# A change to a kernel

A Trainium2 kernel in Tile. Each change is traced through the code before it is run; then its result is given, and at the end why.

## The inputs

From the reference program:

~~~python
D_MODEL = 1024
BATCH = 1
SEQ = 2048
DEPTH = 1
CHUNK = 64
N_HEADS_TOTAL = 16
HEAD_DIM = D_MODEL // N_HEADS_TOTAL
N_HEADS_A = 4
LEFT_CHUNKS = 8
BAND = (LEFT_CHUNKS + 1) * CHUNK
MAX_REL = 128
N_HEADS_B = 4
Q_BLOCK = 128
N_HEADS_C = 8
DECAY_LORA = D_MODEL // 16
AAA_LORA = D_MODEL // 16
GATE_LORA = D_MODEL // 8
WIDTH_A = N_HEADS_A * HEAD_DIM
WIDTH_B = N_HEADS_B * HEAD_DIM
WIDTH_C = N_HEADS_C * HEAD_DIM
MIX_WIDTH = WIDTH_A + WIDTH_B + WIDTH_C
COLS_A = 3 * WIDTH_A
COLS_B = 3 * WIDTH_B + N_HEADS_B
COLS_C = 3 * WIDTH_C + DECAY_LORA + AAA_LORA + GATE_LORA
IN_COLS = COLS_A + COLS_B + COLS_C
C_SPLITS = [int(s) for s in np.cumsum([WIDTH_C, WIDTH_C, WIDTH_C, DECAY_LORA, AAA_LORA])]
D_FF = ((8 * D_MODEL // 3 + 127) // 128) * 128
CONV_W = 3
RMS_EPS = 1e-6
LNX_EPS = 64e-5
NEG_INF = -1e30
kernel_name = "hybrid_chunked_fox_rwkv7_convglu"
_drawn_inputs = setup_inputs
def setup_inputs(seed: int = 0) -> dict:
    key = jax.random.key(seed)
    ks = iter(jax.random.split(key, 32))
    nrm = lambda shape, s: jax.random.normal(next(ks), shape, jnp.float32) * s
    L = DEPTH
    return {
        "x": jax.random.normal(next(ks), (BATCH, SEQ, D_MODEL), jnp.float32),
        "mix_norm_g": 1.0 + nrm((L, D_MODEL), 0.02),
        "w_in": nrm((L, D_MODEL, IN_COLS), D_MODEL ** -0.5),
        "q_norm_a": 1.0 + nrm((L, HEAD_DIM), 0.02),
        "k_norm_a": 1.0 + nrm((L, HEAD_DIM), 0.02),
        "rel_bias": nrm((L, N_HEADS_A, 2 * MAX_REL + 1), 0.5),
        "q_norm_b": 1.0 + nrm((L, HEAD_DIM), 0.02),
        "k_norm_b": 1.0 + nrm((L, HEAD_DIM), 0.02),
        "forget_bias": 3.0 + nrm((L, N_HEADS_B), 0.5),
        "shift_mu": jax.random.uniform(next(ks), (L, COLS_C), jnp.float32),
        "w0": -2.0 + nrm((L, WIDTH_C), 0.5),
        "w2": nrm((L, DECAY_LORA, WIDTH_C), 0.5 * DECAY_LORA ** -0.5),
        "a0": nrm((L, WIDTH_C), 0.1),
        "a2": nrm((L, AAA_LORA, WIDTH_C), AAA_LORA ** -0.5),
        "g2": nrm((L, GATE_LORA, WIDTH_C), GATE_LORA ** -0.5),
        "k_k": 0.85 + nrm((L, N_HEADS_C, HEAD_DIM), 0.05),
        "k_a": 1.0 + nrm((L, N_HEADS_C, HEAD_DIM), 0.05),
        "r_k": nrm((L, N_HEADS_C, HEAD_DIM), 0.1),
        "lnx_g": 1.0 + nrm((L, WIDTH_C), 0.02),
        "lnx_b": nrm((L, WIDTH_C), 0.02),
        "w_out": nrm((L, MIX_WIDTH, D_MODEL), MIX_WIDTH ** -0.5),
        "ffn_norm_g": 1.0 + nrm((L, D_MODEL), 0.02),
        "w_up": nrm((L, D_MODEL, 2 * D_FF), D_MODEL ** -0.5),
        "conv_w": nrm((L, CONV_W, D_FF), CONV_W ** -0.5),
        "conv_b": nrm((L, D_FF), 0.02),
        "w_down": nrm((L, D_FF, D_MODEL), D_FF ** -0.5),
    }
def setup_inputs(seed=0):
    import zlib
    import numpy as np
    out = dict(_drawn_inputs(seed))
    spreads = {}
    factors = {'mix_norm_g': 3.333,
     'q_norm_a': 8.0,
     'k_norm_a': 8.0,
     'rel_bias': 3.243,
     'q_norm_b': 8.0,
     'k_norm_b': 8.0,
     'w2': 2.832,
     'a0': 3.545,
     'k_k': 7.831,
     'lnx_g': 8.0,
     'lnx_b': 7.6,
     'ffn_norm_g': 3.843,
     'conv_b': 5.876}
    for name, (base, spread) in spreads.items():
        noise = np.random.default_rng([zlib.crc32(name.encode()), seed]).standard_normal(out[name].shape)
        drawn = base * np.exp(spread * noise) if base else spread * noise
        out[name] = __import__('jax').numpy.asarray(drawn.astype(out[name].dtype))
    for name, factor in factors.items():
        out[name] = (out[name] * factor).astype(out[name].dtype)
    return out
~~~

## The kernel

This version passes the check below. Parts that the changes do not touch are left out, as marked.

~~~python
import collections
import functools
import itertools
import math
from contextlib import ExitStack
import concourse.bass as bass
import concourse.tile as tile
from concourse import mybir
from concourse._compat import with_exitstack
F32 = mybir.dt.float32
F32R = mybir.dt.float32r
BF16 = mybir.dt.bfloat16
AF = mybir.ActivationFunctionType
ALU = mybir.AluOpType
AX = mybir.AxisListType
PSUM = bass.MemoryType.PSUM
DRAM = bass.MemoryType.DRAM
P = 128
SEQ = 2048
DM = 1024
KT = DM // P
TB = 512
V = lambda nc: nc.vector
G_ = lambda nc: nc.gpsimd
LEV = {'acc': G_, 'w': G_, 'kka': V, 'kf': V, 'rk': V, 'n': V, 'l': V}
NEED = (8, 8, 8, 8, 8, 8, 8, 32)
AHEAD = 3
XG = 4
BUFS = {"fr": 8, "bk": 8, "bp": 4, "fl": 5, "wraw": 3, "wspl": 2, "xt": 4, "pr": 6, "st": 4, "raw": 3, "yh": 5, "xr": 3, "tmp": 5, "wu": 3, "s4": 4, "hid": 4, "x4": 4, "vv": 1}
PACE = 1
BL = ((0, 344), (688, 340), (1368, 340))
HN = 344
OUT = (1024, 2048)
NB = SEQ // TB
DFF = 2816
NF = DFF // P
CHUNK = 64
LN_EPS = 64e-5
RMS_EPS = 1e-6
DECAY = math.exp(-0.5)
NEG = -1e30
CB = 1540
PP = {}
_n = 0
for _name, _w in (
    ("mix_g", 8), ("ffn_g", 8), ("mu", 14), ("w0", 4), ("a0", 4), ("k_k", 4), ("k_a", 4),
    ("r_k", 4), ("lnx_g", 4), ("lnx_b", 4), ("qk_g", 4), ("rel0", 4), ("conv_w", 66), ("conv_b", 22),
    ("fb", 1),
):
    PP[_name] = (_n, _n + _w)
    _n += _w
NPP = _n
CC = {}
_n = 0
for _name, _w in (("ident", 128), ("ones", 128), ("blk", 128), ("ident2", 64), ("m12", 256)):
    CC[_name] = (_n, _n + _w)
    _n += _w
NCC = _n
EXT = 767
EXTT = 383
@with_exitstack
def trunk_kernel(ctx: ExitStack, tc: tile.TileContext, xT, w_in, pp, cst, cau, rel, relr, w2, a2, g2, w_out, w_up, w_down, out, dbg=None):
    nc = tc.nc
    dbg = dbg or {}
    mm = nc.tensor.matmul
    def f(ap):
        return ap.bitcast(F32)
    nc.scalar.preload_act_table_set("natural_log_exp_and_others")
    const = ctx.enter_context(tc.tile_pool(name="const", bufs=1))
    dram = ctx.enter_context(tc.tile_pool(name="dram", bufs=1, space=DRAM))
    pps = const.tile([P, NPP], F32, name="pps")
    csts = const.tile([P, 256], F32, name="csts")
    def par(name, i=0):
        a = PP[name][0] + i
        return pps[:, a : a + 1]
    def cn(name):
        a, b = CC[name]
        return csts[:, a:b] if b <= 256 else cst1[:, a - 256 : b - 256]
    ident = cn("ident")
    eps = const.tile([P, 4], F32, name="eps")
# ... lines 81 to 85 left out
    qkD = dram.tile([8, 2, P, SEQ], F32, name="qkD")
    vD = dram.tile([2, SEQ, 256], F32, name="vD")
    ckD = dram.tile([4, 2, SEQ], F32, name="ckD")
    yD = dram.tile([DM, SEQ], F32, name="yD")
    x2D = dram.tile([DM, SEQ], F32, name="x2D")
    extD = dram.tile([4, P, EXT], F32, name="extD")
    exttD = dram.tile([4, P, EXTT], F32, name="exttD")
    def split(hi, lo, src, hi_eng=None, lo_eng=None):
        (hi_eng or nc.scalar).copy(hi, src) if (hi_eng or nc.scalar) is nc.scalar else hi_eng.tensor_copy(out=hi, in_=src)
        (lo_eng or nc.vector).tensor_tensor(lo, src, f(hi), op=ALU.subtract)
    p1 = ExitStack()
    hTp = p1.enter_context(tc.tile_pool(name="hTp", bufs=1))
    xtp = p1.enter_context(tc.tile_pool(name="xtp", bufs=1))
    ws = p1.enter_context(tc.tile_pool(name="ws", bufs=1))
    wl = p1.enter_context(tc.tile_pool(name="wl", bufs=1))
    flp = p1.enter_context(tc.tile_pool(name="flp", bufs=BUFS["fl"]))
    sp = p1.enter_context(tc.tile_pool(name="sp", bufs=4))
    t2k = p1.enter_context(tc.tile_pool(name="t2k", bufs=1))
    c1 = p1.enter_context(tc.tile_pool(name="c1", bufs=1))
    lzp = p1.enter_context(tc.tile_pool(name="lzp", bufs=2))
    qd = p1.enter_context(tc.tile_pool(name="qd", bufs=2))
    scr = p1.enter_context(tc.tile_pool(name="scr", bufs=2, space=DRAM))
    ps_f = p1.enter_context(tc.tile_pool(name="ps_f", bufs=2, space=PSUM))
    ps_mm = p1.enter_context(tc.tile_pool(name="ps_mm", bufs=3, space=PSUM))
    ps_b = p1.enter_context(tc.tile_pool(name="ps_b", bufs=2, space=PSUM))
    ps_z = p1.enter_context(tc.tile_pool(name="ps_z", bufs=1, space=PSUM))
    def t512(name, tag, dt=F32):
        return (flp if tag == "fl" else t2k).tile([P, TB], dt, name=name, tag=tag, bufs=BUFS[tag])
    x0 = [t512("x0", "fr") for kt in range(KT)]
    for kt in range(KT):
        nc.sync.dma_start(out=x0[kt], in_=xT[kt * P : (kt + 1) * P, 0:TB])
    nc.sync.dma_start(out=pps, in_=pp)
    nc.sync.dma_start(out=csts, in_=cst[:, 0:256])
    cst1 = c1.tile([P, NCC - 256], F32, name="cst1")
    nc.sync.dma_start(out=cst1, in_=cst[:, 256:NCC])
    omu = c1.tile([P, 14], F32, name="omu")
    mu0 = PP["mu"][0]
    nc.vector.tensor_scalar(omu, pps[:, mu0 : mu0 + 14], -1.0, 1.0, op0=ALU.mult, op1=ALU.add)
    nwa = c1.tile([P, 8], F32, name="nwa")
    w00 = PP["w0"][0]
    nc.vector.tensor_scalar(nwa, pps[:, w00 : w00 + 8], -1.0, None, op0=ALU.mult)
    oka = c1.tile([P, 4], F32, name="oka")
    ka0 = PP["k_a"][0]
    nc.vector.tensor_scalar(oka, pps[:, ka0 : ka0 + 4], -1.0, 1.0, op0=ALU.mult, op1=ALU.add)
    qkg = c1.tile([P, 4], F32, name="qkg")
    qg0 = PP["qk_g"][0]
# ... lines 132 to 134 left out
    carry = c1.tile([P, 14], F32, name="carry")
    nc.vector.memset(carry, 0.0)
    ccar = c1.tile([4, 1], F32, name="ccar")
    nc.vector.memset(ccar, 0.0)
    smask = c1.tile([P, TB], F32, name="smask")
# ... lines 140 to 142 left out
    wa = c1.tile([P, TB], F32, name="wa")
    gg = c1.tile([P, TB], F32, name="gg")
# ... lines 145 to 147 left out
    one32 = c1.tile([P, 8, 32], F32, name="one32")
# ... lines 149 to 151 left out
    NR = 2
    KRs, DTs, NOs = [], [], []
    for r in range(NR):
        KR = c1.tile([P, 2, 8, 64], F32, name=f"KR{r}")
        DT = c1.tile([P, 8, P], F32, name=f"DT{r}")
        nc.gpsimd.memset(DT, 0.0)
        NO = c1.tile([P, 8, P], F32, name=f"NO{r}")
        nc.gpsimd.memset(NO, 0.0)
        KRs.append(KR), DTs.append(DT), NOs.append(NO)
    Ss = []
    for i in range(4):
        S = c1.tile([P, P], F32, name=f"S{i}")
        nc.vector.memset(S, 0.0)
        Ss.append(S)
    def load_w(src, n, lo_eng=None):
        w = src.shape[-1]
        raw = wl.tile([P, n, 1040 // n], F32, name="wraw", tag="wraw", bufs=BUFS["wraw"])
        nc.sync.dma_start(out=raw[:, :, 0:w], in_=src.rearrange("(k p) c -> p k c", p=P))
        hi, lo = (ws.tile([P, n, 1040 // n], F32R, name=m, tag=m, bufs=BUFS["wspl"]) for m in ("whi", "wlo"))
        split(hi[:, :, 0:w], lo[:, :, 0:w], raw[:, :, 0:w], None, lo_eng or LEV['w'](nc))
        return hi, lo
    def project(hT, c0):
        hi, lo = load_w(w_in[:, c0 : c0 + P], KT)
        ps = ps_mm.tile([P, TB], F32, name="mm")
        for kt in range(KT):
            mm(ps, hi[:, kt, 0:P], hT[kt][:, 0, :], start=(kt == 0), stop=False)
            mm(ps, hi[:, kt, 0:P], hT[kt][:, 1, :], start=False, stop=False)
            mm(ps, lo[:, kt, 0:P], hT[kt][:, 0, :], start=False, stop=(kt == KT - 1))
            yield 3
        return ps
    def mixed(hT, j, name, m=None):
        ps = yield from project(hT, CB + j * P)
        m = m or t512(name, "fr")
        nc.scalar.activation(m, ps, AF.Identity, scale=omu[:, j : j + 1])
        mu = par("mu", j)
        nc.vector.scalar_tensor_tensor(m[:, 1:TB], ps[:, 0 : TB - 1], mu, m[:, 1:TB], op0=ALU.mult, op1=ALU.add)
        nc.vector.scalar_tensor_tensor(
            m[:, 0:1], carry[:, j : j + 1], mu, m[:, 0:1], op0=ALU.mult, op1=ALU.add
        )
        nc.vector.tensor_copy(out=carry[:, j : j + 1], in_=ps[:, TB - 1 : TB])
        return m
    def sigmoid(dst, src, bias, scale, rows=slice(0, P)):
        nc.scalar.activation(dst, src, AF.Exp, scale=scale, bias=bias)
        nc.scalar.activation(dst, dst, AF.Ln, bias=one[rows])
        nc.scalar.activation(dst, dst, AF.Exp, scale=-1.0)
    def prepare(b, xs):
        acc = t512("acc", "fl")
        def load(kt):
            if b == 0:
                return x0[kt]
            xt = xtp.tile([P, TB], F32, name="xt", bufs=BUFS["xt"])
            nc.sync.dma_start(out=xt, in_=xT[kt * P : (kt + 1) * P, b * TB : (b + 1) * TB])
            return xt
        for kt in range(KT):
            sq = t512("sq", "fl") if kt else acc
            nc.scalar.activation(sq, load(kt), AF.Square)
            if kt:
                LEV['acc'](nc).tensor_tensor(acc, acc, sq, op=ALU.add)
        yield 12
        ps = ps_mm.tile([P, TB], F32, name="mm")
        mm(ps, cn("ones"), acc, start=True, stop=True)
        rsb = xtp.tile([P, TB], F32, name="rsb")
        nc.scalar.activation(rsb, ps, AF.Ln, scale=1.0 / DM, bias=eps[:, 0:1])
        nc.scalar.activation(rsb, rsb, AF.Exp, scale=-0.5)
        def normed(kt):
            xt = load(kt)
            nc.vector.scalar_tensor_tensor(xt, xt, par("mix_g", kt), rsb, op0=ALU.mult, op1=ALU.mult)
            return xt
        n = BUFS["xt"] if b else KT
        xs.extend([normed(kt) for kt in range(n)] + [functools.partial(normed, kt) for kt in range(n, KT)])
    def block_in(xs):
        hT = []
        for kt, xt in enumerate(xs):
            xt = xt() if callable(xt) else xt
            h = hTp.tile([P, 2, TB], F32R, name=f"hT{kt}")
            split(h[:, 0, :], h[:, 1, :], xt, None, LEV['l'](nc))
            hT.append(h)
        return hT
    def lora_in(hT, res):
        lwa = yield from mixed(hT, 12, "lwa", t2k.tile([P, TB], F32, name="lwa", tag="lwa", bufs=1))
        m = lwa[0:64, :]
        sigmoid(m, m, 0.0, -2.0, slice(0, 64))
        nc.scalar.activation(m, m, AF.Identity, scale=2.0, bias=eps[0:64, 3:4])
        lg = yield from mixed(hT, 13, "lg", t2k.tile([P, TB], F32, name="lg", tag="lgs", bufs=2))
        sigmoid(lg, lg, 0.0, -1.0)
        res.update(lwa=lwa, lg=lg)
    def lora(w, lo, i, rows, pool=ps_mm, name="mm"):
        ps = pool.tile([P, TB], F32, name=name)
        mm(ps, w[rows, i * P : (i + 1) * P], lo[rows, :], start=True, stop=True)
        return ps
    def rwkv_front(b, i, hT, lo, res):
        ring = (b * 4 + i) % NR
        KR, DT, NO = KRs[ring], DTs[ring], NOs[ring]
# ... lines 245 to 247 left out
        yield 8
        cum = t512("sigw", "fr")
        sigmoid(cum, wps, nwa[:, i : i + 1], -1.0)
        L = cum
        nc.vector.tensor_tensor_scan(L, smask, cum, 0.0, op0=ALU.mult, op1=ALU.add)
        E = t2k.tile([P, 8, 65], F32, name="E", tag="E", bufs=1)
        nc.gpsimd.memset(E[:, :, 0:1], 1.0)
        nc.scalar.activation(E[:, :, 1:65], L.rearrange("p (c t) -> p c t", t=64), AF.Exp, scale=-DECAY)
        Ei = L
        nc.scalar.activation(Ei, L, AF.Exp, scale=DECAY)
        a = t512("a", "fr")
        sigmoid(a, aps, nwa[:, 4 + i : 5 + i], -1.0)
        k = yield from mixed(hT, 4 + i, "k")
        sq = t512("sq", "fr")
        nc.scalar.activation(sq, k, AF.Square, scale=par("k_k", i))
        r = yield from mixed(hT, i, "r")
        sps = ps_mm.tile([P, TB], F32, name="mm")
        mm(sps, cn("blk"), sq, start=True, stop=True)
        yield 4
        rn = t512("rn", "fr")
        nc.vector.tensor_scalar(rn, sps, 1e-24, None, op0=ALU.max)
        nc.scalar.activation(rn, rn, AF.Ln)
        nc.scalar.activation(rn, rn, AF.Exp, scale=-0.5)
        kk = rn
        nc.vector.scalar_tensor_tensor(kk, k, par("k_k", i), rn, op0=ALU.mult, op1=ALU.mult)
        kka = t512("kka", "fr")
        LEV['kka'](nc).tensor_tensor(kka, kk, a, op=ALU.mult)
        kf = a
        nc.vector.tensor_scalar(a, a, par("k_a", i), oka[:, i : i + 1], op0=ALU.mult, op1=ALU.add)
        LEV['kf'](nc).tensor_tensor(kf, a, k, op=ALU.mult)
        AK = t2k.tile([P, 4, 4, 64], F32, name="AK", tag="AK", bufs=1)
# ... lines 279 to 285 left out
        EC = sp.tile([P, 2, 8], F32, name="EC")
        nc.vector.tensor_copy(out=EC[64:128, 0, :], in_=E[0:64, :, 64])
        nc.vector.tensor_copy(out=EC[64:128, 1, :], in_=E[64:128, :, 64])
        v = t2k.tile([P, TB], F32, name="v", tag="v", bufs=2)
        yield from mixed(hT, 8 + i, "v", v)
        LZ = lzp.tile([P, 4, 2, 2, 3, 64], F32, name="LZ")
        for pp_ in range(0, 4, 2):
            for hp in range(2):
                ps = ps_f.tile([P, 2, 2, P], F32, name="rw")
                rows = slice(hp * 64, hp * 64 + 64)
                for a_ in range(2):
                    for c in range(2):
                        pr = pp_ + a_
                        mm(ps[:, a_, c, :], AK[rows, pr, 2 * c : 2 * c + 2, :], KR[rows, 0:2, pr * 2 + c, :], start=True, stop=True)
                nc.vector.tensor_tensor(
                    LZ[:, pp_ : pp_ + 2, hp, :, 0:2, :].rearrange("p a c s t -> p a c (s t)"),
# ... lines 302 to 306 left out
            ps = ps_f.tile([P, 2, 2, 2, 64], F32, name="rw")
# ... lines 308 to 317 left out
        nD = scr.tile([32, 32, 32], F32, name="nD")
# ... lines 319 to 326 left out
        NT = qd.tile([P, 32, 32], F32, name="NT", bufs=1)
        T = qd.tile([P, 8, 32], F32, name="T", bufs=1)
# ... lines 329 to 334 left out
        tm = qd.tile([P, 80], F32, name="tm", bufs=1)
# ... lines 336 to 342 left out
        iD = scr.tile([32, 32, 32], F32, name="iD")
# ... lines 344 to 350 left out
        bps = ps_mm.tile([P, TB], F32, name="mm")
# ... lines 352 to 355 left out
        bD = scr.tile([P, TB], F32, name="bD")
        nc.sync.dma_start(out=bD, in_=bv)
        res.update(b=b, i=i, lg=lg, KR=KR, DT=DT, NO=NO, LZ=LZ, v=v, bD=bD, EC=EC)
    def rwkv_back(s):
        b, i, lg, KR, DT, NO, LZ, v, bD, EC = (s[n] for n in ("b", "i", "lg", "KR", "DT", "NO", "LZ", "v", "bD", "EC"))
        S = Ss[i]
        Yt = t512("Y", "bp")
        Y = Yt.rearrange("p (a h d) -> p a h d", a=4, h=2)
        halves = (0, 2)
        UVs, Rs, Y0s, Ws, QAs = {}, {}, {}, {}, {}
        for p0 in halves:
            ps = ps_b.tile([P, 2, 2, 2, 64], F32, name="rw")
# ... lines 368 to 371 left out
            UV = UVs[p0] = t512("UV", "bk").rearrange("p (a h c d) -> p a h c d", a=2, h=2, c=2)
            nc.scalar.copy(UV[64:128, :, :, 0, :], ps[0:64, 0])
            nc.vector.tensor_copy(out=UV[0:64, :, :, 1, :], in_=ps[64:128, 0])
            R = Rs[p0] = t512("R", "bk")
            nc.scalar.copy(R.rearrange("p (u s d) -> p u s d", u=4, s=2)[:, :, 0, :], ps[:, 1].rearrange("p a h d -> p (a h) d"))
        yield NEED[0]
        for p0 in halves:
            ps = ps_b.tile([P, 4, 64], F32, name="rw")
# ... lines 380 to 392 left out
        for p0 in halves:
            ps = ps_b.tile([P, 4, P], F32, name="rw")
# ... lines 395 to 399 left out
        for p0 in halves:
            ps = ps_b.tile([P, 4, P], F32, name="rw")
# ... lines 402 to 405 left out
        for p0 in halves:
            ps = ps_b.tile([P, 4, 2, 64], F32, name="rw")
            for u in range(4):
                mm(ps[:, u].rearrange("p s d -> p (s d)"), DT[:, p0 * 2 + u, :], Rs[p0][:, u * P : (u + 1) * P], start=True, stop=True)
            W = Ws[p0] = qd.tile([P, 4, 64], F32, name="W")
# ... lines 411 to 415 left out
        for p0 in halves:
            QA = QAs[p0] = t512("QA", "bk").rearrange("p (a c n) -> p a c n", a=2, c=2)
            for c in range(2):
                ps = ps_b.tile([P, 2, P], F32, name="rw")
# ... lines 420 to 436 left out
        for p0 in halves:
            z = ps_z.tile([P, 2, 2, 2, 64], F32, name="z")
# ... lines 439 to 451 left out
        st = sp.tile([P, 8], F32, name="st")
        nc.vector.tensor_reduce(st, Y8, axis=AX.X, op=ALU.add)
        nc.vector.tensor_scalar(st, st, 1.0 / 64, None, op0=ALU.mult)
        nc.vector.tensor_tensor(Y8, Y8, st.unsqueeze(2).to_broadcast([P, 8, 64]), op=ALU.subtract)
        ysq = t512("ysq", "bp")
        nc.scalar.activation(ysq, Yt, AF.Square)
        st2 = sp.tile([P, 8], F32, name="st2")
# ... lines 459 to 463 left out
        ps = ps_b.tile([P, TB], F32, name="rw")
        for pr in range(4):
            nc.tensor.transpose(ps[:, pr * P : (pr + 1) * P], Y[:, pr].rearrange("p h d -> p (h d)"), ident)
        yl = t512("yl", "bp")
        nc.scalar.activation(yl, ps, AF.Identity, scale=par("lnx_g", i), bias=par("lnx_b", i))
# ... lines 469 to 474 left out
    def qk_in(b, hT, n):
        ts_ = slice(b * TB, (b + 1) * TB)
        ps = yield from project(hT, (0, 128, 256, 384, 768, 896, 1024, 1152)[n])
# ... lines 478 to 480 left out
        sps = ps_mm.tile([P, TB], F32, name="mm")
# ... lines 482 to 486 left out
        nc.vector.scalar_tensor_tensor(rn, ps, g, rn, op0=ALU.mult, op1=ALU.mult)
# ... lines 488 to 492 left out
    def v_in(b, hT, g):
# ... lines 494 to 497 left out
        for tt in range(4):
            ps = ps_mm.tile([P, TB], F32, name="mm")
# ... lines 500 to 506 left out
            vs = qd.tile([P, 260], F32, name="vs", bufs=2)
            nc.scalar.copy(vs[:, 0:n], ps[:, 0:n])
            nc.sync.dma_start(out=vD[g, b * TB + tt * P : b * TB + (tt + 1) * P, :], in_=vs[:, 0:256])
            if g == 1:
                lfp = ps_f.tile([P, TB], F32, name="rw")
# ... lines 512 to 516 left out
        ts_ = slice(b * TB, (b + 1) * TB)
# ... lines 518 to 529 left out
        ch = t512("ch", "fl", F32R)[0:4, :]
# ... lines 531 to 551 left out
    def weave(back, *streams):
        stream = itertools.chain(*streams)
        for need in back or ():
            while need > 0:
                w = next(stream, None)
                if w is None:
                    break
                need -= w
        for _ in stream:
            pass
    def fill(b, hT, names):
        return pipelined([v_in(b, hT, int(n[1])) if n[0] == "v" else qk_in(b, hT, int(n[1])) for n in names.split()])
    plan = ["q0 q1 v0", "q2 q3", "q4 q5 v1", "q6 q7", ""]
    last = ["", "q0", "q2", "v0", ""]
    def bias_rows():
        for n, src, dst, c0 in ((EXT, rel, extD, 512), (EXTT, relr, exttD, 0)):
            row = wl.tile([4, 1040], F32, name="row", tag="wraw", bufs=BUFS["wraw"])
            nc.sync.dma_start(out=row[:, c0 : c0 + 255], in_=src[:, 1:256])
            flat = slice(1, 512) if c0 else slice(255, EXTT)
            nc.sync.dma_start(out=row[:, n : n + 1], in_=rel[:, 0:1])
            nc.vector.tensor_copy(out=row[:, flat], in_=row[:, n : n + 1].to_broadcast([4, flat.stop - flat.start]))
            if c0:
                nc.vector.tensor_copy(out=row[:, 0:1], in_=row[:, n : n + 1])
            rowD = dram.tile([4, n], F32, name="rowD")
# ... lines 576 to 581 left out
    for b in range(NB):
        hT = block_in(xs)
        xs = []
        jobs = plan if b + 1 < NB else last
        lo = {}
        for i in range(4):
            res = {}
            weave(
                back,
                lora_in(hT, lo) if i == 0 else (),
                rwkv_front(b, i, hT, lo, res),
                prepare(b + 1, xs) if i == 2 and b + 1 < NB else (),
                fill(b, hT, jobs[i]),
            )
            back = rwkv_back(res)
            if b == 1 and i == 1:
                bias_rows()
    weave(None, fill(b, hT, "q1 q3 v1"))
# ... lines 600 to 602 left out
    c3 = p3.enter_context(tc.tile_pool(name="c3", bufs=1, side="right"))
    p2 = ExitStack()
    w3 = p2.enter_context(tc.tile_pool(name="w3", bufs=2, side="right"))
    cA = p2.enter_context(tc.tile_pool(name="cA", bufs=1))
    hd0 = p2.enter_context(tc.tile_pool(name="hd0", bufs=1))
    qp = p2.enter_context(tc.tile_pool(name="qp", bufs=1))
    sm = p2.enter_context(tc.tile_pool(name="sm", bufs=3))
    c2 = p2.enter_context(tc.tile_pool(name="c2", bufs=1))
    hd1 = p2.enter_context(tc.tile_pool(name="hd1", bufs=1))
    pt = p2.enter_context(tc.tile_pool(name="pt", bufs=BUFS["pr"]))
    ps_s = p2.enter_context(tc.tile_pool(name="ps_s", bufs=1, space=PSUM))
    ps_t = p2.enter_context(tc.tile_pool(name="ps_t", bufs=BUFS["st"], space=PSUM))
    ps_o = p2.enter_context(tc.tile_pool(name="ps_o", bufs=2, space=PSUM))
    idb = c2.tile([P, P], BF16, name="idb")
    nc.vector.tensor_copy(out=idb, in_=ident)
    caub = c2.tile([P, 2, P], BF16, name="caub")
    cauf = c2.tile([P, 2, P], F32, name="cauf")
    nc.sync.dma_start(out=cauf, in_=cau)
    nc.vector.tensor_copy(out=caub, in_=cauf)
    TS = cA.tile([P, 4, 640], F32, name="TS")
    TR = cA.tile([P, 4, 256], F32, name="TR")
    def bias(h):
        a = extD[h].rearrange("q j -> (q j)")[127 : 127 + P * (EXT - 1)]
        nc.sync.dma_start(out=TS[:, h, :], in_=a.rearrange("(q j) -> q j", q=P)[:, 0:640])
        a = exttD[h].rearrange("q j -> (q j)")[127 : 127 + P * (EXTT - 1)]
        nc.sync.dma_start(out=TR[:, h, :], in_=a.rearrange("(q j) -> q j", q=P)[:, 0:256])
        nc.gpsimd.memset(TS[0:64, h, 576:640], NEG)
        nc.gpsimd.memset(TS[64:128, h, 0:64], NEG)
        nc.gpsimd.memset(TR[64:128, h, 0:64], NEG)
    NQ = 4
    KVs, Qs = [], []
    for r, hd in enumerate((hd0, hd1)):
        K1 = hd.tile([P, SEQ], F32R, name=f"K1{r}")
        K2 = hd.tile([70, SEQ], F32R, name=f"K2{r}")
        V = hd.tile([P, 16, P], F32, name=f"V{r}")
        nc.gpsimd.memset(f(K2[64:68, :]), 1.0)
        nc.gpsimd.memset(V[:, :, 64:128], 1.0)
        KVs.append((K1, K2, V))
    for r in range(NQ):
        Q1 = qp.tile([P, TB], F32R, name=f"Q1{r}")
        Q2 = qp.tile([70, TB], F32R, name=f"Q2{r}")
        QM = qp.tile([70, TB], F32R, name=f"QM{r}")
        for q in (Q2, QM):
            nc.gpsimd.memset(f(q[64:70, :]), 1.0)
        nc.gpsimd.memset(f(QM[64:68, :]), 0.0)
        Qs.append((Q1, Q2, QM))
    def head(n, c=0, parts=1):
        g, h = divmod(n, 4)
        qt, hp = g * 4 + h // 2, h % 2
        rows = slice(hp * 64, hp * 64 + 64)
        K1, K2, V = KVs[n % 2]
        ts_ = slice(c * SEQ // parts, (c + 1) * SEQ // parts)
        js = slice(c * 16 // parts, (c + 1) * 16 // parts)
        nc.sync.dma_start(out=f(K1[0:64, ts_]), in_=qkD[qt + 2, 0, rows, ts_])
        nc.sync.dma_start(out=f(K1[64:128, ts_]), in_=qkD[qt + 2, 1, rows, ts_])
        nc.sync.dma_start(out=f(K2[0:64, ts_]), in_=qkD[qt + 2, 0, rows, ts_])
        if g == 1:
            nc.sync.dma_start(out=f(K2[68:70, ts_]), in_=ckD[h, :, ts_])
        nc.sync.dma_start(out=V[:, js, 0:64], in_=vD[g, ts_, h * 64 : h * 64 + 64].rearrange("(j p) d -> p j d", p=P))
    def queries(n, qb):
        g, h = divmod(n, 4)
        qt, hp = g * 4 + h // 2, h % 2
        rows = slice(hp * 64, hp * 64 + 64)
        tq = slice(qb * TB, (qb + 1) * TB)
        Q1, Q2, QM = Qs[(n * 4 + qb) % NQ]
        nc.sync.dma_start(out=f(Q1[0:64, :]), in_=qkD[qt, 0, rows, tq])
        nc.sync.dma_start(out=f(Q1[64:128, :]), in_=qkD[qt, 0, rows, tq])
        nc.sync.dma_start(out=f(Q2[0:64, :]), in_=qkD[qt, 1, rows, tq])
        if g == 1:
            nc.sync.dma_start(out=f(QM[0:64, :]), in_=qkD[qt, 0, rows, tq])
    def shift(n, qb):
# ... lines 674 to 676 left out
        M = sm.tile([P, 4], F32, name="M")
        for il in range(4):
# ... lines 679 to 681 left out
            if g == 0:
                j0 = max(0, i - 4)
                nk = (i + 1 - j0) * P
                ps = ps_s.tile([P, 1024], F32, name="s")
                junk = sm.tile([P, 640], BF16, name="sj", bufs=2)
                if nk <= 512:
                    nn = max(nk, 256)
                    mm(ps[:, 0:nn], Q1[0:64, qs], K1[0:64, j0 * P : j0 * P + nn], start=True, stop=True)
                    sv, tv, ja = ps[:, 0:nk], TS[:, h, 640 - nk : 640], junk[:, 0:nk]
                else:
                    for hf in range(2):
                        k0 = j0 * P + hf * 320
                        mm(ps[:, hf * 512 : hf * 512 + 320], Q1[0:64, qs], K1[0:64, k0 : k0 + 320], start=True, stop=True)
                    sv = ps.rearrange("p (a k) -> p a k", a=2)[:, :, 0:320]
                    tv = TS[:, h, :].rearrange("p (a k) -> p a k", a=2)
                    ja = junk.rearrange("p (a k) -> p a k", a=2)
                nc.vector.tensor_tensor_reduce(ja, sv, tv, 1.0, -3e38, op0=ALU.add, op1=ALU.max, accum_out=m)
                yield
            else:
                n_all = (i + 1) * P
                m2 = sm.tile([P, 2], F32, name="m2") if n_all > 1024 else None
                for k0 in range(0, n_all, 1024):
                    nk = min(1024, n_all - k0)
                    ps = ps_s.tile([P, 1024], F32, name="s")
                    for s0 in range(0, nk, 512):
                        n1 = min(512, nk - s0)
                        last = k0 + s0 + n1 == n_all
                        nn = max(n1, 256)
                        mm(ps[:, s0 : s0 + nn], QM[:, qs], K2[:, k0 + s0 : k0 + s0 + nn], start=True, stop=not last)
                        if last:
                            mm(ps[:, s0 + n1 - P : s0 + n1], idb, caub[:, 0, :], start=False, stop=True)
                    mo = m if m2 is None else m2[:, k0 // 1024 : k0 // 1024 + 1]
                    nc.vector.tensor_reduce(mo, ps[:, 0:nk], axis=AX.X, op=ALU.max)
                    yield
                if m2 is not None:
                    nc.vector.tensor_tensor(m, m2[:, 0:1], m2[:, 1:2], op=ALU.max)
        mp = ps_s.tile([P, 1024], F32, name="s")
# ... lines 719 to 728 left out
    def attend(n, qb):
        g, h = divmod(n, 4)
        K1, K2, V = KVs[n % 2]
        Q1, Q2, QM = Qs[(n * 4 + qb) % NQ]
        ex = 68 if g == 0 else 70
        ops = ps_o.tile([P, TB], F32, name="o")
        order = [0, 1, 2, 3] + ([-1, -2, -3, -4] if g == 0 else list(range(-1, -4 * qb - 1, -1)))
        order = [jl for jl in order if 4 * qb + jl >= 0]
        for idx, jl in enumerate(order):
            j = 4 * qb + jl
            lo = max(0, jl * P)
            hi = min(TB, jl * P + 640) if g == 0 else TB
            clo, chi = (lo, hi) if hi - lo >= 256 else ((0, 256) if lo == 0 else (256, 512))
            ps = ps_t.tile([P, TB], F32, name="st")
            ks = slice(j * P, (j + 1) * P)
            diag = g == 1 and jl >= 0
            mm(ps[:, clo:chi], K1[:, ks], Q1[:, clo:chi], start=True, stop=False)
            mm(ps[:, clo:chi], K2[0:ex, ks], Q2[0:ex, clo:chi], start=False, stop=not diag)
            if diag:
                mm(ps[:, lo : lo + P], idb, caub[:, 1, :], start=False, stop=True)
            pr = pt.tile([P, TB], F32, name="pr")
            if g == 0:
                n0, n1 = max(lo, jl * P), min(hi, jl * P + 256)
                if n1 > n0:
                    nr = pt.tile([P, 256], F32, name="nr", bufs=2)
                    a0 = n0 - jl * P
                    nc.vector.tensor_tensor(nr[:, 0 : n1 - n0], ps[:, n0:n1], TR[:, h, a0 : a0 + n1 - n0], op=ALU.add)
                    nc.scalar.activation(pr[:, n0:n1], nr[:, 0 : n1 - n0], AF.Exp)
                f0 = max(lo, jl * P + 256)
                e0 = min(hi, jl * P + 576)
                if e0 > f0:
                    nc.scalar.activation(pr[:, f0:e0], ps[:, f0:e0], AF.Exp, bias=par("rel0", h))
                if hi > e0:
                    nc.gpsimd.memset(pr[0:64, e0:hi], 0.0)
                    nc.scalar.activation(pr[64:128, e0:hi], ps[64:128, e0:hi], AF.Exp, bias=par("rel0", h)[64:128])
            else:
                nc.scalar.activation(pr[:, lo:hi], ps[:, lo:hi], AF.Exp)
            def weigh(idx=idx, j=j, lo=lo, hi=hi, pr=pr):
                mm(ops[:, lo:hi], V[:, j, :], pr[:, lo:hi], start=(idx == 0), stop=(idx == len(order) - 1))
                if idx == len(order) - 1:
                    finish(g, h, qb, ops)
            pending.append(weigh)
            if len(pending) > AHEAD:
                pending.popleft()()
            yield len(order)
    def finish(g, h, qb, ops):
        rl = pt.tile([64, TB], F32, name="rl", bufs=2)
        nc.scalar.activation(rl, ops[64:128, :], AF.Ln)
        nc.scalar.activation(rl, rl, AF.Exp, scale=-1.0)
        yo = pt.tile([64, TB], F32, name="yo", bufs=2)
        nc.vector.tensor_tensor(yo, ops[0:64, :], rl, op=ALU.mult)
        nc.gpsimd.dma_start(out=yD[g * 256 + h * 64 : g * 256 + h * 64 + 64, qb * TB : (qb + 1) * TB], in_=yo)
    wo = c3.tile([P, 2, KT, DM], F32R, name="wo")
    def load_wo(kt):
        raw = w3.tile([P, DM], F32, name="wor")
        nc.sync.dma_start(out=raw, in_=w_out[kt * P : (kt + 1) * P, :])
        split(wo[:, 0, kt, :], wo[:, 1, kt, :], raw)
    units = [(n, qb) for n in range(8) for qb in range(4)]
    shifts = [shift(*u) for u in units]
# ... lines 788 to 792 left out
    for u in range(2):
        for _ in shifts[u]:
            pass
    for c in (2, 3):
        head(0, c, 4)
# ... lines 798 to 800 left out
    for u, (n, qb) in enumerate(units):
        if qb == 1 and n + 1 < 8:
            head(n + 1)
        sh = shifts[u + 2] if u + 2 < len(units) else ()
        k = 0
        for step, total in enumerate(attend(n, qb)):
            if step == AHEAD and 4 <= u + 3 < len(units):
                queries(*units[u + 3])
            k += 8
            while k >= total:
                next(sh, None) if sh else None
                k -= total
        for _ in sh:
            pass
        if qb == 3:
            load_wo(n)
    while pending:
        pending.popleft()()
    p2.close()
    p4 = ExitStack()
    wr4 = p4.enter_context(tc.tile_pool(name="wr4", bufs=BUFS["raw"]))
    c4 = p4.enter_context(tc.tile_pool(name="c4", bufs=1))
    ps_x = p4.enter_context(tc.tile_pool(name="ps_x", bufs=8, space=PSUM))
    y3 = p3.enter_context(tc.tile_pool(name="y3", bufs=2, side="right"))
    def raw4(shape):
        return wr4.tile(shape, F32, name="raw", tag="raw")
    def bank():
        return ps_x.tile([P, TB], F32, name="ps", tag="ps")
    rsb = [c4.tile([P, 2 * HN], F32, name=f"rsb{b}") for b in range(len(BL))]
    def build(Bs, b, src, tmp):
        n = BL[b][1]
        for j in range(4):
            h1, h2 = src(j), src(j + 4)
            for kt, h in ((j, h1), (j + 4, h2)):
                nc.vector.scalar_tensor_tensor(
                    h[:, 0 : 2 * n], h[:, 0 : 2 * n], par("ffn_g", kt), rsb[b][:, 0 : 2 * n], op0=ALU.mult, op1=ALU.mult
                )
            b11, b12, b21, b22 = h1[:, 0:n], h1[:, n : 2 * n], h2[:, 0:n], h2[:, n : 2 * n]
            t1, t2, t3, t4 = (tmp()[:, 0:n] for _ in range(4))
            nc.gpsimd.tensor_tensor(t3, b22, b12, op=ALU.subtract)
            nc.gpsimd.tensor_tensor(t2, t3, b11, op=ALU.add)
            nc.gpsimd.tensor_tensor(t1, b12, b11, op=ALU.subtract)
            nc.gpsimd.tensor_tensor(t4, t2, b21, op=ALU.subtract)
            for p, o in enumerate((b11, b21, t2, t3, t1, b22, t4)):
                split(Bs[p][:, j, 0, 0:n], Bs[p][:, j, 1, 0:n], o)
                yield
    def factors():
        return [c4.tile([P, 4, 2, HN], F32R, name=f"B{p}") for p in range(7)]
    def tmp3():
        return y3.tile([P, HN], F32, name="tmp", tag="tmp", bufs=BUFS["tmp"])
    Y0 = [y3.tile([P, 2 * HN], F32, name=f"Y0{ct}", bufs=1) for ct in range(KT)]
    work, todo = iter(()), None
    for b, (t0, n) in enumerate(BL):
        for hf in range(2):
            ts_ = slice(t0 + hf * n, t0 + hf * n + n)
            cs = slice(hf * n, hf * n + n)
            pss = [bank()[:, 0:n] for ct in range(KT)]
            for k in range(KT):
                kt = (k + 4) % KT
                yr = raw4([P, HN])[:, 0:n]
                nc.sync.dma_start(out=yr, in_=yD[kt * P : (kt + 1) * P, ts_])
                yh = y3.tile([P, 2, HN], F32R, name="yh", bufs=BUFS["yh"])[:, :, 0:n]
                split(yh[:, 0], yh[:, 1], yr)
                for ct in range(KT):
                    ch = slice(ct * P, (ct + 1) * P)
                    mm(pss[ct], wo[:, 0, kt, ch], yh[:, 0], start=(k == 0), stop=False)
                    mm(pss[ct], wo[:, 0, kt, ch], yh[:, 1], start=False, stop=False)
                    mm(pss[ct], wo[:, 1, kt, ch], yh[:, 0], start=False, stop=(k == KT - 1))
                if k == 3 and todo is not None:
                    todo()
                    todo = None
                    if b == 1 and hf == 0:
                        Bs = factors()
                        work = build(Bs, 0, lambda kt: Y0[kt], tmp3)
                for _ in itertools.islice(work, 2):
                    pass
            acc = rsb[b][:, cs]
            for ct in range(KT):
                xt = Y0[ct][:, cs] if b == 0 else y3.tile([P, HN], F32, name="xr", bufs=BUFS["xr"])[:, 0:n]
                nc.sync.dma_start(out=xt, in_=xT[ct * P : (ct + 1) * P, ts_])
                nc.vector.tensor_tensor(xt, xt, pss[ct], op=ALU.add)
                nc.sync.dma_start(out=x2D[ct * P : (ct + 1) * P, ts_], in_=xt)
                sq = tmp3()[:, 0:n] if ct else acc
                nc.scalar.activation(sq, xt, AF.Square)
                if ct:
                    (nc.vector if ts_.stop == SEQ else nc.gpsimd).tensor_tensor(acc, acc, sq, op=ALU.add)
            def stats(r=acc, n=n):
                ps = bank()[:, 0:n]
                mm(ps, cn("ones"), r, start=True, stop=True)
                nc.scalar.activation(r, ps, AF.Ln, scale=1.0 / DM, bias=eps[:, 0:1])
                nc.scalar.activation(r, r, AF.Exp, scale=-0.5)
            todo = stats
    for _ in work:
        pass
    p3.close()
    a4 = p4.enter_context(tc.tile_pool(name="a4", bufs=1))
    ws4 = p4.enter_context(tc.tile_pool(name="ws4", bufs=BUFS["wu"]))
    wd4 = p4.enter_context(tc.tile_pool(name="wd4", bufs=2))
    s4 = p4.enter_context(tc.tile_pool(name="s4", bufs=BUFS["s4"]))
    hb4 = p4.enter_context(tc.tile_pool(name="hb4", bufs=BUFS["hid"]))
    u4 = p4.enter_context(tc.tile_pool(name="u4", bufs=4))
    t4 = p4.enter_context(tc.tile_pool(name="t4", bufs=2))
    x4 = p4.enter_context(tc.tile_pool(name="x4", bufs=BUFS["x4"]))
    gcar = a4.tile([P, NF, 2], F32, name="gcar")
    nc.vector.memset(gcar, 0.0)
    G = 2
    cw0, cb0 = PP["conv_w"][0], PP["conv_b"][0]
    def tmp4():
        return u4.tile([P, HN], F32, name="u", tag="u")
    def up_w(fi):
        raws = []
        for part in range(2):
            raw = raw4([P, KT, P])
            nc.sync.dma_start(out=raw, in_=w_up[fi, part])
            raws.append(raw)
        (a11, a12), (a21, a22) = ((r[:, 0:4], r[:, 4:8]) for r in raws)
        s1, s2, s3, s_4 = (s4.tile([P, 4, P], F32, name="S", tag="S") for _ in range(4))
        nc.gpsimd.tensor_tensor(s1, a21, a22, op=ALU.add)
        nc.gpsimd.tensor_tensor(s2, s1, a11, op=ALU.subtract)
        nc.gpsimd.tensor_tensor(s3, a11, a21, op=ALU.subtract)
        nc.gpsimd.tensor_tensor(s_4, a12, s2, op=ALU.subtract)
        return a11, a12, s2, s3, s1, s_4, a22
    def ffn_up(Bs, left, fi, n):
        def product(p):
            whl = ws4.tile([P, 2, 4, P], F32R, name="wu")
            split(whl[:, 0], whl[:, 1], left[p])
            ps = bank()[:, 0:n]
            for kt in range(4):
                mm(ps, whl[:, 0, kt, :], Bs[p][:, kt, 0, 0:n], start=(kt == 0), stop=False)
                mm(ps, whl[:, 0, kt, :], Bs[p][:, kt, 1, 0:n], start=False, stop=False)
                mm(ps, whl[:, 1, kt, :], Bs[p][:, kt, 0, 0:n], start=False, stop=(kt == 3))
            return ps
        gt = t4.tile([P, 2 + 2 * HN], F32, name="gt")
        vv = t4.tile([P, 2 * HN], F32, name="vv", bufs=BUFS["vv"])
        u, u3 = tmp4()[:, 0:n], tmp4()[:, 0:n]
        nc.gpsimd.tensor_copy(out=gt[:, 0:2], in_=gcar[:, fi, :])
        nc.scalar.copy(u, product(0))
        nc.vector.tensor_tensor(gt[:, 2 : 2 + n], u, product(1), op=ALU.add)
        p4 = product(6)
        nc.vector.tensor_tensor(u, u, product(2), op=ALU.add)
        nc.vector.tensor_tensor(u3, u, product(3), op=ALU.add)
        nc.vector.tensor_tensor(vv[:, 0:n], u3, p4, op=ALU.subtract)
        ps = product(4)
        nc.vector.tensor_tensor(u, u, ps, op=ALU.add)
        nc.vector.tensor_tensor(vv[:, n : 2 * n], u3, ps, op=ALU.add)
        nc.vector.tensor_tensor(gt[:, 2 + n : 2 + 2 * n], u, product(5), op=ALU.add)
        nc.gpsimd.tensor_copy(out=gcar[:, fi, :], in_=gt[:, 2 * n : 2 * n + 2])
        cv = t4.tile([P, 2 * HN], F32, name="cv")[:, 0 : 2 * n]
        cw = [pps[:, cw0 + tap * NF + fi : cw0 + tap * NF + fi + 1] for tap in range(3)]
        nc.scalar.activation(cv, gt[:, 2 : 2 + 2 * n], AF.Identity, scale=cw[2], bias=pps[:, cb0 + fi : cb0 + fi + 1])
        for tap in (1, 0):
            nc.vector.scalar_tensor_tensor(cv, gt[:, tap : tap + 2 * n], cw[tap], cv, op0=ALU.mult, op1=ALU.add)
        nc.scalar.activation(cv, cv, AF.Silu)
        nc.vector.tensor_tensor(cv, cv, vv[:, 0 : 2 * n], op=ALU.mult)
        hid = hb4.tile([P, 2, 2 * HN], F32R, name="hid")
        split(hid[:, 0, 0 : 2 * n], hid[:, 1, 0 : 2 * n], cv)
        return hid
    def down_w(fi):
        raw = raw4([P, DM])
        nc.sync.dma_start(out=raw, in_=w_down[fi * P : (fi + 1) * P, :])
        wd = wd4.tile([P, 2, DM], F32R, name="wd")
        split(wd[:, 0], wd[:, 1], raw, None, nc.gpsimd)
        return wd
    def ffn_down(acc, grp, n):
        for ct in range(KT):
            ch = slice(ct * P, (ct + 1) * P)
            for hf in range(2):
                cs = slice(hf * n, hf * n + n)
                ps = bank()[:, 0:n]
                for u, (hid, wd) in enumerate(grp):
                    mm(ps, wd[:, 0, ch], hid[:, 0, cs], start=(u == 0), stop=False)
                    mm(ps, wd[:, 0, ch], hid[:, 1, cs], start=False, stop=False)
                    mm(ps, wd[:, 1, ch], hid[:, 0, cs], start=False, stop=(u == G - 1))
                nc.vector.tensor_tensor(acc[ct][:, cs], acc[ct][:, cs], ps, op=ALU.add)
                yield
    left_ = None
    for b, (t0, n) in enumerate(BL):
        ts_ = slice(t0, t0 + 2 * n)
        acc = [a4.tile([P, 2 * HN], F32, name=f"acc{ct}") for ct in range(KT)]
        for ct in range(KT):
            nc.sync.dma_start(out=acc[ct][:, 0 : 2 * n], in_=x2D[ct * P : (ct + 1) * P, ts_])
        ready, work = [], iter(())
        for fi in range(NF):
            left = left_ if left_ is not None else up_w(fi)
            ready.append(ffn_up(Bs, left, fi, n))
            if todo is not None:
                todo()
                todo = None
            left_ = up_w((fi + 1) % NF) if fi + 1 < NF or b + 1 < len(BL) else None
            if G < len(ready) and fi < NF - G:
                for _ in ffn_down(acc, list(zip(ready, wds)), n):
                    pass
                ready = ready[G:]
            if fi % G == 0 and fi < NF - G:
                wds = [down_w(fi + u) for u in range(G)]
        if b + 1 < len(BL):
            t1, n1 = BL[b + 1]
            def load(kt, t1=t1, n1=n1):
                xt = x4.tile([P, 2 * HN], F32, name="x4")
                nc.sync.dma_start(out=xt[:, 0 : 2 * n1], in_=x2D[kt * P : (kt + 1) * P, t1 : t1 + 2 * n1])
                return xt
            Bs = factors()
            work = build(Bs, b + 1, load, tmp4)
        while ready:
            for _ in ffn_down(acc, list(zip(ready, wds)), n):
                for _ in itertools.islice(work, PACE):
                    pass
            ready = ready[G:]
            if ready:
                wds = [down_w(NF - G + u) for u in range(G)]
        for _ in work:
            pass
        for ct in range(KT):
            nc.sync.dma_start(out=out[ct * P : (ct + 1) * P, ts_], in_=acc[ct][:, 0 : 2 * n])
    p4.close()
    for name, t in (("yD", yD), ("x2D", x2D), ("qkD", qkD), ("vD", vD), ("ckD", ckD)):
        if name in dbg:
            nc.sync.dma_start(out=dbg[name], in_=t)
def lay_out(inputs):
# ... lines 1020 to 1022 left out
    def cols(a, n):
        return np.ascontiguousarray(a.reshape(n, P).T)
    pk = np.zeros((P, NPP), f32)
    def put(name, a):
        pk[: a.shape[0], PP[name][0] : PP[name][1]] = a
# ... lines 1028 to 1049 left out
    return {
        "xT": np.ascontiguousarray(g["x"][0].T),
        "w_in": np.ascontiguousarray(g["w_in"][0]),
        "pp": pk,
# ... lines 1054 to 1060 left out
        "w_out": np.ascontiguousarray(g["w_out"][0]),
        "w_up": np.ascontiguousarray(g["w_up"][0].reshape(KT, P, 2, NF, P).transpose(3, 2, 1, 0, 4)),
        "w_down": np.ascontiguousarray(g["w_down"][0]),
    }
_INS = ["xT", "w_in", "pp", "cst", "cau", "rel", "relr", "w2", "a2", "g2", "w_out", "w_up", "w_down"]
def kernel(**inputs):
    import concourse.bacc as _bacc
    import concourse.tile as _tile
    from concourse.bass_utils import run_bass_kernel_spmd as _run
    nc = _bacc.Bacc("TRN2", target_bir_lowering=False, num_devices=1)
    data = lay_out(inputs)
    arrays, args = {}, []
    for name in _INS:
        arrays[f"in_{name}_dram"] = data[name]
        args.append(nc.dram_tensor(f"in_{name}_dram", data[name].shape, F32, kind="ExternalInput").ap())
    args.append(nc.dram_tensor("out_0_dram", OUT, F32, kind="ExternalOutput").ap())
# ... lines 1077 to 1081 left out
~~~

## The check

Each version is built for the chip and then run in the instruction-level simulator with its race detector on. The run must end, and the outputs must be finite and agree with the reference within bounds. A version can fail by a data race, a semaphore race, a deadlock, NaN or inf, wrong values, a read of memory that it has not written, or a refusal by the build. The simulator fills memory that was never written with NaN and refuses most reads of bytes that still belong to an earlier tile. Tile gives a tile its slot at its first write; tiles of one tag take their slots in the order in which the code first writes them, while other ready work may be reordered; a deadlock over slots is found when the kernel is built. The race detector takes semaphore waits and drains, with what follows from them, as order. Queue order serves between TensorE's matmuls and transposes, except in the row-tile case below; on another engine it does not order a compute instruction's write after an earlier compute instruction's read, whatever the distance. It also counts as data races, when nothing orders them, two engines on one PSUM bank and 32-partition quadrant, reads included; two matmuls from different row tiles of one tiling mode into one bank and quadrant; and two Pool instructions in which different Q7 cores both read or both write the same 16 partitions, the cores being counted from each operand's start partition. A wait on an engine's compute instruction covers its earlier compute instructions. Most reads of SBUF or PSUM bytes last written under another tensor's name are refused, padding included.

## Change 1, to the kernel above

~~~diff
--- before.py
+++ after.py
@@ -26,8 +26,10 @@
 NEED = (8, 8, 8, 8, 8, 8, 8, 32)
 AHEAD = 3
 XG = 4
-BUFS = {"fr": 8, "bk": 8, "bp": 4, "fl": 5, "wraw": 3, "wspl": 2, "xt": 4, "pr": 6, "st": 4, "raw": 3, "yh": 5, "xr": 3, "tmp": 5, "wu": 3, "s4": 4, "hid": 4, "x4": 4, "vv": 1}
+BUFS = {"fr": 8, "bk": 8, "bp": 4, "fl": 5, "wraw": 3, "wspl": 2, "xt": 4, "pr": 6, "st": 4, "raw": 3, "yh": 6, "xr": 3, "tmp": 5, "wu": 3, "s4": 4, "hid": 4, "x4": 4, "vv": 1}
 PACE = 1
+KSTAT = 1
+WPACE = 5
 BL = ((0, 344), (688, 340), (1368, 340))
 HN = 344
 OUT = (1024, 2048)
@@ -848,36 +850,48 @@
         return [c4.tile([P, 4, 2, HN], F32R, name=f"B{p}") for p in range(7)]
     def tmp3():
         return y3.tile([P, HN], F32, name="tmp", tag="tmp", bufs=BUFS["tmp"])
-    Y0 = [y3.tile([P, 2 * HN], F32, name=f"Y0{ct}", bufs=1) for ct in range(KT)]
-    work, todo = iter(()), None
+    work, todo, Y = iter(()), None, None
     for b, (t0, n) in enumerate(BL):
+        done = Y
         for hf in range(2):
             ts_ = slice(t0 + hf * n, t0 + hf * n + n)
             cs = slice(hf * n, hf * n + n)
-            pss = [bank()[:, 0:n] for ct in range(KT)]
+            pss = [bank()[:, 0:n] for ct in range(KT - (todo is not None))]
+            yhs = []
+            def add(k, ct):
+                kt, ch = (k + 4) % KT, slice(ct * P, (ct + 1) * P)
+                mm(pss[ct], wo[:, 0, kt, ch], yhs[k][:, 0], start=(k == 0), stop=False)
+                mm(pss[ct], wo[:, 0, kt, ch], yhs[k][:, 1], start=False, stop=False)
+                mm(pss[ct], wo[:, 1, kt, ch], yhs[k][:, 0], start=False, stop=(k == KT - 1))
             for k in range(KT):
                 kt = (k + 4) % KT
                 yr = raw4([P, HN])[:, 0:n]
                 nc.sync.dma_start(out=yr, in_=yD[kt * P : (kt + 1) * P, ts_])
                 yh = y3.tile([P, 2, HN], F32R, name="yh", bufs=BUFS["yh"])[:, :, 0:n]
                 split(yh[:, 0], yh[:, 1], yr)
-                for ct in range(KT):
-                    ch = slice(ct * P, (ct + 1) * P)
-                    mm(pss[ct], wo[:, 0, kt, ch], yh[:, 0], start=(k == 0), stop=False)
-                    mm(pss[ct], wo[:, 0, kt, ch], yh[:, 1], start=False, stop=False)
-                    mm(pss[ct], wo[:, 1, kt, ch], yh[:, 0], start=False, stop=(k == KT - 1))
-                if k == 3 and todo is not None:
+                yhs.append(yh)
+                for ct in range(len(pss)):
+                    add(k, ct)
+                if k == KSTAT and todo is not None:
                     todo()
                     todo = None
+                    pss.append(bank()[:, 0:n])
+                    for k_ in range(k + 1):
+                        add(k_, KT - 1)
                     if b == 1 and hf == 0:
                         Bs = factors()
-                        work = build(Bs, 0, lambda kt: Y0[kt], tmp3)
-                for _ in itertools.islice(work, 2):
+                        work = build(Bs, 0, lambda kt, done=done: done[kt], tmp3)
+                for _ in itertools.islice(work, WPACE):
                     pass
+            if hf == 0:
+                for _ in work:
+                    pass
+                Y = [y3.tile([P, 2 * HN], F32, name=f"Y{ct}", bufs=1) for ct in range(KT)]
+                for ct in range(KT):
+                    nc.sync.dma_start(out=Y[ct][:, 0 : 2 * n], in_=xT[ct * P : (ct + 1) * P, t0 : t0 + 2 * n])
             acc = rsb[b][:, cs]
             for ct in range(KT):
-                xt = Y0[ct][:, cs] if b == 0 else y3.tile([P, HN], F32, name="xr", bufs=BUFS["xr"])[:, 0:n]
-                nc.sync.dma_start(out=xt, in_=xT[ct * P : (ct + 1) * P, ts_])
+                xt = Y[ct][:, cs]
                 nc.vector.tensor_tensor(xt, xt, pss[ct], op=ALU.add)
                 nc.sync.dma_start(out=x2D[ct * P : (ct + 1) * P, ts_], in_=xt)
                 sq = tmp3()[:, 0:n] if ct else acc
~~~

### Trace

1. The hunks, in order.
   - `BUFS`: `"yh"` goes from 5 to 6. `KSTAT = 1` and `WPACE = 5` are new.
   - The up-front `Y0{ct}` tiles are removed. `Y` starts as None, and `done = Y` is taken at each block.
   - `pss` holds 8 banks, or 7 while `todo` is pending. A list `yhs` and a function `add` are new.
   - The statistics step moves from k = 3 to k = `KSTAT`. An eighth bank is appended after it, with catch-up matmuls.
   - `build` reads `done[kt]`, advanced 5 units per k instead of 2.
   - At `hf == 0` the remaining work is drained, new `Y{ct}` tiles are made and one DMA loads both halves. The `xr` tag disappears.

2. Space in `y3`, per partition. One `yh` is 2·344·4 = 2752 bytes, so the tag grows by 2752. Three `xr` slots of 1376 bytes, 4128 in all, are gone. The eight `Y` tiles of 2752 bytes replace eight `Y0` tiles of the same size, under eight different names with `bufs=1`. The net change is −1376 bytes. PSUM stays at `bufs=8` of [P, 512] fp32, which is the eight 2 KiB banks the Trainium skill's page on PSUM gives per partition.

3. First trip, b = 0, hf = 0. `todo` is None, so `KT - False` is 8 and `pss` has 8 banks. For each k, `add(k, ct)` runs over ct 0..7 with `yhs[k]`, which was appended just before. `k == KSTAT and todo is not None` is false. Each bank gets `start` at k = 0 and `stop` on the third matmul at k = 7, the same operands as the removed lines. `work` is empty, so the drain does nothing.

4. Second trip, b = 0, hf = 1. `todo` is set, so 7 banks are taken, for ct 0..6. At k = 0 the loop runs `range(len(pss))` = 7. At k = 1 it covers ct 0..6 again, then `todo()` takes a bank, then `pss.append(...)`, then `add(0, 7)` and `add(1, 7)`. From k = 2 on `len(pss)` is 8. Is the eighth sum complete? Its contributions are k = 0, 1, then 2..7, each once; `start` is on k = 0, issued first in that bank, and `stop` is on k = 7. TensorE keeps matmuls in program order, and the group has its own bank, so no other group's clear reaches its bits.

5. Can the ninth bank request hang? At that point 7 banks are open and the statistics tile takes the eighth, which was freed when `nc.vector.tensor_tensor(xt, xt, pss[ct], ...)` for ct = 7 of the earlier half read it. The statistics matmul needs `acc`, whose chain is the earlier half's adds and squares. These need the earlier half's banks, `Y` and `tmp` slots, nothing from the present `pss`. After `nc.scalar.activation(r, ps, AF.Ln, ...)` reads the bank it is released, and `pss[7]` takes it; the slot allocator draws from free slots. So no cycle forms.

6. Do the held `yh` tiles change that? `yhs[0]` and `yhs[1]` stay live until the catch-up matmuls. With 6 slots, tiles k = 2..5 can be written meanwhile, and k = 6 waits for `yhs[0]`. The release of `yhs[0]` depends on the statistics bank only, which step 5 shows does not depend on tile 6. Earlier-half `yh` tiles end with their own matmuls. `add` looks up `yhs` and `pss` late, but it is called only in the iteration that defines both, and only with the current k or with 0 and 1 while those tiles are still held.

7. The following half reuses banks: its first 7 come from the released ct 0..6, its statistics from another released bank, its eighth from the statistics bank. The two engines that read a bank (VectorE for the sums, ScalarE for the logarithm) work on different tiles, and two live tiles do not share a bank.

8. `Y` for b = 0. At the end of hf = 0 the DMA fills columns 0..687 from `xT[..., 0:688]`. hf = 0 uses `cs` = 0:344, and hf = 1 uses 344:688 of the same list, since `Y` is not reassigned there. Is the second half written before its add reads it? The only write is that one DMA to the same tile, and the tile dependency makes VectorE wait for it. For b = 1 the columns are 0..679 from 688..1367, and for b = 2 from 1368..2047, ending at 2048 exactly. All reads stop at 2n, so the 8 unwritten columns at n = 340 are not touched.

9. Middle trip, b = 1, hf = 0: `done` is the b = 0 list, taken before `Y` is rebound, and the lambda binds it by default argument. At k = 1 `todo()` writes `rsb[0]`'s second half; the first half was written in b = 0, hf = 1. Then `factors()` and `build(Bs, 0, ...)` start, so `rsb[0][:, 0:688]` is fully written in code order before `build` reads it. `build` scales `done[j]` in place; the `x2D` DMAs and squares that read those tiles come earlier in the code, so the write follows them by tracked dependency.

10. Does the new `Y{ct}` overwrite `done` too early? The tag has one slot. `build` yields 4·7 = 28 times; 5 per k from k = 1 to k = 7 allows 35, and `for _ in work: pass` drains the rest before the new `y3.tile` calls. All accesses to the old tile therefore precede the new tile in code, and its first write, the DMA, waits for their release. `build` needs only `rsb[0]`, the old tiles, `tmp` slots and `Bs`, none of which waits for the new `Y`, so the one slot cannot lock.

11. `tmp` has 5 slots and `build` keeps 4 per j. The squares of b = 1, hf = 0 call `tmp3()` after the drain, so their first writes follow all of `build`'s. Squares before `build` belong to b = 0 and are consumed by the `acc` adds that feed the statistics. No square of the current half is needed by `build`. This order closes.

12. Last trips, b = 2. `Y` is rebound at hf = 0 after the b = 1 tiles have been read by their `x2D` DMAs and squares; `done` is not used. `work` is exhausted and yields nothing. The final `todo` is left for the FFN loop as before, and its `r=acc, n=n` are bound by default. The FFN reads x2 from `x2D`, whose stores still cover every column of every row. `p3.close()` follows the drained `work`, so no `Y` reader crosses it.

13. New operands: the wide `Y` load is a plain HBM to SBUF DMA over 128 partitions, with no cast. The matmul operands are the former slices. No Pool instruction gains a new partition offset. Lines left out of `rwkv_back` and others do not touch these pools in any printed line.

14. Weighing: no unordered access, missing write or changed sum was found. The riskiest new access is the eighth bank's late start behind the statistics bank; it is closed by the Ln activation that frees that bank, together with `add(k_, KT - 1)` over k_ = 0, 1. Some doubt remains over slot handling in the scheduler. The forecast is that the version should pass.

Verdict before the run: it passes the check (chance of passing: 90 in 100).

### Result

The version passed the check.

## Why change 1 passed

A near version deadlocked:

~~~text
DeadlockException: Deadlock detected!
Tile Y0_15209 (needed by I-15217, InstDMACopy from kernel.py::884) is waiting for a slot of tag 'Y0' (without tag= or offset=, a tile's tag is its name) of pool 'y3' (bufs=1); all of that tag's slots are held by Y0_14526.
Tile Y1_15210 (needed by I-15218, InstDMACopy from kernel.py::884) is waiting for a slot of tag 'Y1' (without tag= or offset=, a tile's tag is its name) of pool 'y3' (bufs=1); all of that tag's slots are held by Y1_14527.
[cut]
~~~

From that version to this one:

~~~diff
--- before.py
+++ after.py
@@ -29,5 +29,5 @@
 BUFS = {"fr": 8, "bk": 8, "bp": 4, "fl": 5, "wraw": 3, "wspl": 2, "xt": 4, "pr": 6, "st": 4, "raw": 3, "yh": 6, "xr": 3, "tmp": 5, "wu": 3, "s4": 4, "hid": 4, "x4": 4, "vv": 1}
 PACE = 1
-KSTAT = 2
+KSTAT = 1
 WPACE = 5
 BL = ((0, 344), (688, 340), (1368, 340))
@@ -857,5 +857,11 @@
             ts_ = slice(t0 + hf * n, t0 + hf * n + n)
             cs = slice(hf * n, hf * n + n)
-            pss = [bank()[:, 0:n] for ct in range(KT)]
+            pss = [bank()[:, 0:n] for ct in range(KT - (todo is not None))]
+            yhs = []
+            def add(k, ct):
+                kt, ch = (k + 4) % KT, slice(ct * P, (ct + 1) * P)
+                mm(pss[ct], wo[:, 0, kt, ch], yhs[k][:, 0], start=(k == 0), stop=False)
+                mm(pss[ct], wo[:, 0, kt, ch], yhs[k][:, 1], start=False, stop=False)
+                mm(pss[ct], wo[:, 1, kt, ch], yhs[k][:, 0], start=False, stop=(k == KT - 1))
             for k in range(KT):
                 kt = (k + 4) % KT
@@ -864,12 +870,13 @@
                 yh = y3.tile([P, 2, HN], F32R, name="yh", bufs=BUFS["yh"])[:, :, 0:n]
                 split(yh[:, 0], yh[:, 1], yr)
-                for ct in range(KT):
-                    ch = slice(ct * P, (ct + 1) * P)
-                    mm(pss[ct], wo[:, 0, kt, ch], yh[:, 0], start=(k == 0), stop=False)
-                    mm(pss[ct], wo[:, 0, kt, ch], yh[:, 1], start=False, stop=False)
-                    mm(pss[ct], wo[:, 1, kt, ch], yh[:, 0], start=False, stop=(k == KT - 1))
+                yhs.append(yh)
+                for ct in range(len(pss)):
+                    add(k, ct)
                 if k == KSTAT and todo is not None:
                     todo()
                     todo = None
+                    pss.append(bank()[:, 0:n])
+                    for k_ in range(k + 1):
+                        add(k_, KT - 1)
                     if b == 1 and hf == 0:
                         Bs = factors()
~~~

The riskiest place is b = 1, `hf == 0`. The new `Y{ct}` tiles have `bufs=1`, so their first write, the `xT` DMA, waits until `build` has finished with `done`. `build` needs `rsb[0]`, hence `todo()`, hence a PSUM bank. The banks of the present `pss` are freed only by `nc.vector.tensor_tensor(xt, xt, pss[ct], ...)`, which needs the new `Y`.

The line that breaks the cycle is `pss = [bank()[:, 0:n] for ct in range(KT - (todo is not None))]`: seven banks are held, and the statistics take a bank that the earlier half frees. Only then come `pss.append(...)` and the `add(k_, KT - 1)` catch-up.

The near version took all eight at k = 0, so `todo()` needed a ninth from `bufs=8`. The message shows `Y0_15209` waiting for the slot held by `Y0_14526`. The bank wait is likely the cut part. The deciding rules come from the code (`bufs=1`, `bufs=8`) and the stated check: a slot is given at the first write, in code order within a tag.

The kernel before the change also asked for a ninth bank, but b = 1 added into separate `xr` tiles, so banks were freed without `build`. The near version found its cycle at build, so it gives no program for a chip. This version on a chip: not run.

The trace in hindsight. Steps 5 and 10 together decided it: the statistics bank needs "nothing from the present `pss`", and `build`'s needs include "none of which waits for the new `Y`". Step 5 alone would not show why the bank matters; the one-slot `Y` does.

Step 6 is false where it says the release of `yhs[0]` "depends on the statistics bank only". `add(0, ct)` for ct 0..6 reads it too, so seven further banks are needed, along with the appended one. These are freed by the earlier half or the statistics, so the conclusion stands.

The recounts hold: −1376 bytes, 28 units against 35, nine bank requests, columns ending at 2048. The pass settles step 14's doubt over slot handling for the build. No step rested on left-out lines.

To carry over. When separate tiles are replaced by one-slot tiles reused across blocks, follow what must finish before the old tile is released, and check that this chain needs no PSUM bank held by sums that wait for the new tile.
